# A change to a kernel

A Trainium2 kernel in raw Bass. Each change is traced through the code before it is run; then its result is given, and at the end why.

## The inputs

From the reference program:

~~~python
D_MODEL = 2048
BATCH = 1
SEQ = 512
DEPTH = 1
HEAD_DIM = 64
DIFF_HEADS = D_MODEL // 4 // (2 * HEAD_DIM)
FOX_HEADS = D_MODEL // 4 // HEAD_DIM
NSA_HEADS = D_MODEL // 2 // HEAD_DIM
NSA_GROUPS = 4
NSA_HPG = NSA_HEADS // NSA_GROUPS
CMP_BLOCK = 32
CMP_STRIDE = 16
CMP_HIDDEN = 256
SEL_BLOCK = 64
SEL_TOPK = 16
WINDOW = 512
QBLK = 128
NUM_BUCKETS = 32
MAX_DISTANCE = 128
N_GROUPS = 8
EXPERTS_PER_GROUP = 8
N_EXPERTS = N_GROUPS * EXPERTS_PER_GROUP
TOP_K_EXPERTS = 2
D_EXPERT = D_MODEL // 8
MOE_CHUNK = 128
RMS_EPS = 1e-6
NEG_INF = -1e30
SEL_FORCE = 1e4
D_IN = sum(SPLIT_SIZES)
D_MIX = DIFF_HEADS * 2 * HEAD_DIM + FOX_HEADS * HEAD_DIM + NSA_HEADS * HEAD_DIM
kernel_name = "hybrid_diff_fox_nsa_hmoe"
_drawn_inputs = setup_inputs
def setup_inputs(seed: int = 0) -> dict:
    key = jax.random.key(seed)
    ks = jax.random.split(key, 24)
    def nrm(k, shape, scale):
        return jax.random.normal(k, shape, jnp.float32) * scale
    return {
        "x": nrm(ks[0], (BATCH, SEQ, D_MODEL), 1.0),
        "ln1": 1.0 + nrm(ks[1], (DEPTH, D_MODEL), 0.02),
        "w_in": nrm(ks[2], (DEPTH, D_MODEL, D_IN), D_MODEL ** -0.5),
        "diff_lambda": nrm(ks[3], (DEPTH, 4, HEAD_DIM), 0.1),
        "diff_subln": 1.0 + nrm(ks[4], (DEPTH, 2 * HEAD_DIM), 0.02),
        "fox_bf": 1.0 + 3.0 * jax.random.uniform(ks[5], (DEPTH, FOX_HEADS), jnp.float32),
        "cmp_pos_k": nrm(ks[6], (DEPTH, CMP_BLOCK, HEAD_DIM), 0.1),
        "cmp_w1_k": nrm(ks[7], (DEPTH, CMP_BLOCK * HEAD_DIM, CMP_HIDDEN), (CMP_BLOCK * HEAD_DIM) ** -0.5),
        "cmp_w2_k": nrm(ks[8], (DEPTH, CMP_HIDDEN, HEAD_DIM), CMP_HIDDEN ** -0.5),
        "cmp_pos_v": nrm(ks[9], (DEPTH, CMP_BLOCK, HEAD_DIM), 0.1),
        "cmp_w1_v": nrm(ks[10], (DEPTH, CMP_BLOCK * HEAD_DIM, CMP_HIDDEN), (CMP_BLOCK * HEAD_DIM) ** -0.5),
        "cmp_w2_v": nrm(ks[11], (DEPTH, CMP_HIDDEN, HEAD_DIM), CMP_HIDDEN ** -0.5),
        "t5_table": nrm(ks[12], (NUM_BUCKETS, DIFF_HEADS + NSA_HEADS), 0.5),
        "w_out": nrm(ks[13], (DEPTH, D_MIX, D_MODEL), D_MIX ** -0.5),
        "ln2": 1.0 + nrm(ks[14], (DEPTH, D_MODEL), 0.02),
        "router_group_w": nrm(ks[15], (DEPTH, D_MODEL, N_GROUPS), D_MODEL ** -0.5),
        "router_group_b": nrm(ks[16], (DEPTH, N_GROUPS), 0.01),
        "router_expert_w": nrm(ks[17], (DEPTH, D_MODEL, N_EXPERTS), D_MODEL ** -0.5),
        "router_expert_b": nrm(ks[18], (DEPTH, N_EXPERTS), 0.01),
        "w_gate": nrm(ks[19], (DEPTH, N_EXPERTS, D_MODEL, D_EXPERT), D_MODEL ** -0.5),
        "w_up": nrm(ks[20], (DEPTH, N_EXPERTS, D_MODEL, D_EXPERT), D_MODEL ** -0.5),
        "w_down": nrm(ks[21], (DEPTH, N_EXPERTS, D_EXPERT, D_MODEL), D_EXPERT ** -0.5),
        "ln_f": 1.0 + nrm(ks[22], (D_MODEL,), 0.02),
    }
def setup_inputs(seed=0):
    import zlib
    import numpy as np
    out = dict(_drawn_inputs(seed))
    spreads = {}
    factors = {'diff_lambda': 8.0,
     'diff_subln': 13.616,
     'cmp_pos_k': 42.181,
     'router_group_b': 16.552,
     'router_expert_b': 27.818,
     'ln_f': 7.974,
     'cmp_w1_k': 2.998,
     'cmp_w2_k': 2.75,
     'cmp_pos_v': 4.65,
     'ln2': 5.193}
    for name, (base, spread) in spreads.items():
        noise = np.random.default_rng([zlib.crc32(name.encode()), seed]).standard_normal(out[name].shape)
        drawn = base * np.exp(spread * noise) if base else spread * noise
        out[name] = __import__('jax').numpy.asarray(drawn.astype(out[name].dtype))
    for name, factor in factors.items():
        out[name] = (out[name] * factor).astype(out[name].dtype)
    return out
~~~

## The kernel

This version passes the check below. Parts that the changes do not touch are left out, as marked.

~~~python
import math
from contextlib import ExitStack
import numpy as np
# ... lines 4 to 9 stand in the diff
ACT = mybir.ActivationFunctionType
AX_X = mybir.AxisListType.X
P = 128
D = 2048
T = 512
NT = T // P
KT = D // P
HD = 64
# ... lines 18 to 25 left out
CMP_PAD = 32
# ... lines 27 to 31 left out
N_GROUPS = 8
PER_GROUP = 8
E_ALL = N_GROUPS * PER_GROUP
D_EXPERT = D // 8
EPS = 1e-6
# ... lines 37 to 65 left out
UNITS = 4
# ... lines 67 to 69 left out
CAP = 64
# ... lines 71 to 100 left out
class Chain:
    def __init__(self, eng, sem):
        self.eng, self.sem, self.base, self.reg, self.per, self.local = eng, sem, 0, None, 0, 0
# ... lines 104 to 109 left out
    def __call__(self, ins):
        ins.then_inc(self.sem, 1)
        self.local += 1
        if self.reg is None:
            self.base, self.local = self.base + 1, 0
            self.eng.wait_ge(self.sem, self.base)
        else:
            self.eng.wait_ge(self.sem, self.reg * self.per + (self.base + self.local))
class Fence:
    def __init__(self, eng, sem):
        self.eng, self.sem = eng, sem
    def __call__(self):
        self.eng.sem_inc(self.sem, 1)
# ... lines 123 to 136 left out
LANDED_BEFORE = {"diff": {1: 16, 2: 16, 3: 16},
                 "fox": {s: 16 * (1 + UNITS) for s in (1, 2, 3)},
                 "nsa": {0: 48, **{s: 16 * (1 + 2 * UNITS) for s in (1, 2, 3)}}}
LANDED_PER = {"diff": {1: 16, 2: 16, 3: 16}, "fox": {1: 16, 2: 16, 3: 16}, "nsa": {0: 16, 1: 16, 2: 32, 3: 32}}
LANDED_END = {s: LANDED_BEFORE["nsa"][s] + UNITS * LANDED_PER["nsa"][s] for s in range(4)}
# ... lines 142 to 144 left out
def hybrid_block_moe_kernel(nc, x_in, ln1, w_in, diff_lambda, diff_subln, fox_bf, cmp_pos_k, cmp_w1_k,
# ... lines 146 to 148 left out
    with ExitStack() as ctx:
        def sb(name, shape, dt=F32):
            return ctx.enter_context(nc.sbuf_tensor(name, shape, dt))
        def psum(name, shape):
            return ctx.enter_context(nc.psum_tensor(name, shape, F32))
        def sem(name):
            return ctx.enter_context(nc.semaphore(name))
        strip_dram = nc.dram_tensor("strip_scratch", [T5_HEADS, P * STRIP], F32, kind="Internal").ap()
        negc_dram = nc.dram_tensor("negc_scratch", [FOX_HEADS, T], F32, kind="Internal").ap()
        h2_dram = nc.dram_tensor("h2_scratch", [T, D], F32, kind="Internal").ap()
# ... lines 159 to 179 stand in the diff
        negc = mix[:, :, D // 2:D].rearrange("p u (h t) -> p u h t", h=2)
        bias = region(AT0, T5_HEADS, 2 * P)
        st_q = [region(AT0 + (20 + 2 * j) * KB, T) for j in range(2)]
        st_k = region(AT0 + 24 * KB, T)
        st_v = region(AT0 + 26 * KB, NT, P)
# ... lines 185 to 194 left out
        xg = [region(RING0 - 16 * KB + 8 * KB * b, D) for b in range(2)]
        y_sb = [region(RING0 + 8 * KB * b, D) for b in range(2)]
        xT = region(RING0 + 16 * KB, KT, CAP)
        silu = region(RING0 + 20 * KB, D_EXPERT)
        hid = region(RING0 + 21 * KB, D_EXPERT)
        hidT = region(RING0 + 22 * KB, 2, CAP)
        y_rows = [[region(HT0 + (2 * b + k) * 8 * KB, D) for k in range(2)] for b in range(2)]
        out_sb = [region(RING0 + 8 * KB * b, D) for b in range(2)]
# ... lines 203 to 209 stand in the diff
        tri = consts[:, C_TRI:C_TRI + TRI_W]
        ones = consts[:, C_TRI + T:C_TRI + T + P]
# ... lines 212 to 215 left out
        at = [0]
        def tiny(*shape):
            n = int(np.prod(shape))
            a = small[:, at[0]:at[0] + n]
            at[0] += n
            if len(shape) == 1:
                return a
            names = "abcd"[:len(shape)]
            return a.rearrange(f"p ({' '.join(names)}) -> p {' '.join(names)}",
                               **{k: v for k, v in zip(names[1:], shape[1:])})
# ... lines 226 to 229 left out
        ss = tiny(NT)
        rstd = tiny(NT)
# ... lines 232 to 237 left out
        cmx = tiny(2, 2)
        rsum = tiny(2, 2)
        rinv = tiny(2, 2)
        csum = tiny(2, 2)
        coef = tiny(2, 2)
# ... lines 243 to 248 stand in the diff
        lam_sb = sb("lam_sb", [P, 4, HD])
        fg = sb("fg", [P, NT, MISC])
        fz = sb("fz", [P, 3, NT, FOX_HEADS])
        w2k_sb = sb("w2k_sb", [P, 2, 2, HD])
        w2v_sb = sb("w2v_sb", [P, 2, HD])
        kcT = sb("kcT", [P, GROUPS, CMP_PAD])
        kc_live = sb("kc_live", [P, CMP_PAD])
        vblk = region(AT0 + 52 * KB, GROUPS, 4 * HD)
        slot_i = sb("slot_i", [CAP, E_ALL], I32)
        slot_f = sb("slot_f", [CAP, 2, E_ALL])
        tok_i = sb("tok_i", [CAP, E_ALL], I32)
# ... lines 260 to 265 stand in the diff
        gl_a = region(MIX0 + 2 * KB, 2, 2, GROUPS * N_CMP)
        gl_h = region(MIX0 + 8 * KB, 2, 2, GROUPS * N_CMP)
        sq_last = region(RING0 + 16 * KB, D)
        logits = region(AT0 + 5 * KB, NT, N_GROUPS + E_ALL)
        e_log, top1, top2, cand, chosen = [region(AT0 + 6 * KB + KB // 4 + j * KB, NT, E_ALL) for j in range(5)]
        strip_sb = region(AT0 + 26 * KB, STRIP)
        negc_sb = region(AT0 + 22 * KB, T)
        S = psum("S", [P, 2, 2, T])
        PT = psum("PT", [P, 2, T])
        O = psum("O", [P, 2, 2, P])
        PJ = psum("PJ", [P, T])
# ... lines 277 to 285 left out
        landed = [sem(f"ring{s}_landed") for s in range(4)]
# ... lines 287 to 289 left out
        ms_ready, root_ready = sem("ms_ready"), sem("root_ready")
# ... lines 291 to 303 left out
                                                         sem("cmp_normed"))
        transposed, pT_copied_a, pT_copied_v = sem("transposed"), sem("pT_copied_a"), sem("pT_copied_v")
# ... lines 306 to 317 stand in the diff
                                                             sem("most_ready"), sem("dest_ready"))
        far_ready, far_stored, slots_stored, slots_in, slots_ready = (
            sem("far_ready"), sem("far_stored"), sem("slots_stored"), sem("slots_in"), sem("slots_ready"))
        xg_cleared, g_copied, s_copied = sem("xg_cleared"), sem("g_copied"), sem("s_copied")
        gathered = [sem(f"gathered{b}") for b in range(2)]
        scattered = [sem(f"scattered{b}") for b in range(2)]
# ... lines 324 to 335 left out
        w_cols = w_in[0].rearrange("(p k) n -> p k n", k=KT)
        wo_rows = w_out[0].rearrange("(c k p) n -> p c k n", p=P, k=4)
        gate_rows = w_gate[0].rearrange("e (p k) n -> p e (k n)", k=KT)
        up_rows = w_up[0].rearrange("e (p k) n -> p e (k n)", k=KT)
        down_rows = w_down[0].rearrange("e (p k) n -> p e (k n)", k=2)
# ... lines 341 to 346 stand in the diff
        @block.sync
        def _(sp):
            sp.dma_start(consts[:], table).then_inc(consts_in, 16)
            for t in range(NT):
                sp.dma_start(x_sb[:, t, :], x_rows[:, t, :]).then_inc(x_in_sem[t], 16)
# ... lines 352 to 369 left out
            def load(slot, *pieces):
                at = 0
                for col, n in pieces:
                    sp.dma_start(ring[slot][:, :, at:at + n], w_cols[:, :, bass.ds(col, n)]).then_inc(landed[slot], 16)
# ... lines 374 to 415 left out
                load_unit("nsa", u, lambda j: u * 4 + (PRE_TILES + 6 * UNITS + j - 3))
            for m in range(NT):
# ... lines 418 to 427 stand in the diff
            with nc.allow_non_contiguous_dma("router weights"):
                for dst, src in rw_w:
                    sp.dma_start(dst, src[0].rearrange("(k p) n -> p k n", p=P)).then_inc(rw_in, 16)
            def load_expert(e, b):
# ... lines 432 to 440 stand in the diff
            sp.wait_ge(h2_stored, 16 * NT)
            sp.wait_ge(logits_ready, 1)
            load_expert(1, 1)
            def expert_loads(c):
                with sp.Fori(0, PAIRS - 1) as i:
                    for b in range(2):
                        e = c * E_ALL + i * 2 + b
                        sp.wait_ge(gu_done, e + 1)
                        nxt = bass.ds(i * 2 + (b + 2), 1)
                        sp.dma_start(ex_gu[b][:, 0:1, :], gate_rows[:, nxt, :]).then_inc(gu_in[b], 16)
                        sp.dma_start(ex_gu[b][:, 1:2, :], up_rows[:, nxt, :]).then_inc(gu_in[b], 16)
# ... lines 452 to 455 left out
            sp.wait_ge(most_ready, 1)
            most = sp.value_load(most_i[0:1, 0:1], min_val=0, max_val=T)
            with sp.If(most > CAP):
                with sp.Fori(1, PASSES) as c:
# ... lines 460 to 464 left out
                    sp.dma_start(slot_i[:], slot_rows[bass.ds(c * CAP, CAP), :]).then_inc(pass_in, 16)
                    expert_loads(c)
                sp.wait_ge(down_done, E_ALL * PASSES)
                for b in range(2):
                    sp.wait_ge(scattered[b], 16 * PAIRS * PASSES)
            with sp.Else():
                sp.wait_ge(down_done, E_ALL)
                for b in range(2):
                    sp.wait_ge(scattered[b], 16 * PAIRS)
            sp.dma_start(lnf_sb, row_to_all(ln_f, 0, D)).then_inc(lnf_in, 16)
# ... lines 475 to 486 left out
        def _(pool):
            fence = Fence(pool, pool_fence)
            nc.gpsimd.memset(far_i[:], OUT_OF_RANGE).then_inc(far_ready, 1)
# ... lines 490 to 495 stand in the diff
                                        asg_i[:, j:j + 1], None,
# ... lines 497 to 527 stand in the diff
                    pool.wait_ge(s_copied, e + 1)
# ... lines 529 to 547 stand in the diff
                    pool.wait_ge(pass_ready, c)
                    expert_rows(c)
            with pool.Else():
                pool.wait_ge(most_ready, 1)
        @block.tensor
        def _(pe):
            mm = nc.tensor.matmul
            fence = Fence(pe, pe_fence)
            pe.sem_inc(transposed, CREDIT)
# ... lines 557 to 573 left out
            pe.wait_ge(landed[0], 32)
# ... lines 575 to 579 left out
            for j, slot in enumerate((1, 2, 3, 0)):
                pe.wait_ge(landed[slot], 16 if slot else 48)
# ... lines 582 to 584 left out
            def project(kind, u, j, lo, hi):
                name, slot = TILES[kind][j]
                n = len(TILES[kind])
                if lo == 0:
                    pe.wait_ge(landed[slot], u * LANDED_PER[kind][slot]
# ... lines 590 to 633 left out
            def scores(kind, u, pr, qb, par):
                for half in range(2):
                    rows = slice(half * HD, (half + 1) * HD)
                    cols = slice(qb * P, (qb + 1) * P)
# ... lines 638 to 657 left out
            def values(kind, u, pr, qb, par, n):
# ... lines 659 to 664 left out
                else:
                    for half in range(2):
                        cols = {"diff": slice(0, P), "fox": slice(half * HD, (half + 1) * HD),
# ... lines 668 to 700 left out
                values(kind, u, pr, qb, s % 2, n0 + s)
            for seg, after in SEGMENTS:
# ... lines 703 to 745 stand in the diff
                for i in range(t + 1):
                    ins = mm(Oflat[:, t * E_ALL:(t + 1) * E_ALL], tri[:, 3 * P - 1:4 * P - 1] if i == t else ones,
                             chosen[:, i, :], start=i == 0, stop=i == t)
            for i in range(NT):
                ins = mm(PT[:, 0, 0:E_ALL], ones, chosen[:, i, :], start=i == 0, stop=i == NT - 1)
# ... lines 751 to 753 left out
            def turn_gathered(e, k, b):
                pe.wait_ge(gathered[b], k * 16 + 16)
# ... lines 756 to 804 left out
            pe.wait_ge(most_ready, 1)
# ... lines 806 to 809 left out
            with pe.Else():
                pe.wait_ge(most_ready, 1)
        @block.scalar
        def _(act):
            fn = nc.scalar.activation
            act.sem_inc(exp_done, CREDIT)
            def root(of, count):
                act.wait_ge(ms_ready, count)
                fn(of, of, ACT.Sqrt).then_inc(root_ready, 1)
            Oflat = O[:].rearrange("p a b c -> p (a b c)")
            for t in range(NT):
                act.wait_ge(x_in_sem[t], 16)
                fn(h_rows[:, t, :], x_sb[:, t, :], ACT.Square, accum_out=ss[:, t:t + 1]).then_inc(row_sum, 1)
# ... lines 823 to 825 left out
                fn(h_rows[:, t, :], x_sb[:, t, :], ACT.Identity, scale=rstd[:, t:t + 1]).then_inc(rows_ready, 1)
            act.wait_ge(strip_ready, 1)
            fn(strip_sb[0:T5_HEADS, :], Oflat[0:T5_HEADS, 0:STRIP], ACT.Copy).then_inc(strip_copied, 1)
            act.wait_ge(projected, 1)
            fn(fg[:].rearrange("p t n -> p (t n)"), PJ[:, 0:NT * MISC], ACT.Copy).then_inc(staged, 1)
            act.wait_ge(staged, 1)
            fn(gates, fg[:, :, FOX_HEADS:], ACT.Exp, scale=-1.0).then_inc(g_exp, 1)
            act.wait_ge(lam_ready, 1)
            fn(lam_e, lam2, ACT.Exp).then_inc(lam_exp, 1)
            act.wait_ge(f_in, 1)
            fn(fz[:, 1], fz[:, 0], ACT.Abs).then_inc(f_exp, 1)
            act.wait_ge(f_exp, 1)
            fn(fz[:, 1], fz[:, 1], ACT.Exp, scale=-1.0).then_inc(f_exp, 1)
            act.wait_ge(f_exp, 2)
            fn(fz[:, 1], fz[:, 1], ACT.Ln, bias=1.0).then_inc(f_log, 1)
# ... lines 841 to 861 left out
            fn(negc_sb[0:FOX_HEADS, :], PT[0:FOX_HEADS, 1, :], ACT.Copy, scale=-1.0).then_inc(cum_copied_a, 1)
            act.wait_ge(gelu_in, 1)
            fn(gl_a, gl_a, ACT.Tanh, scale=math.sqrt(2 / math.pi)).then_inc(gelu_tanh, 1)
            act.wait_ge(hidden_ready, 1)
            act.wait_ge(staged, 4)
            fn(v_live, st_v, ACT.Copy).then_inc(live_v, 1)
# ... lines 868 to 880 left out
            def copy_pT(kind, qb, n):
                act.wait_ge(transposed, n + (1 + CREDIT))
                w = P if kind == "cmp" else (qb + 1) * P
                fn(pT[:, 0, 0:w], PT[:, 0, 0:w], ACT.Copy).then_inc(pT_copied_a, 1)
            def unit(seg, u, nkind, nu):
# ... lines 886 to 896 left out
                if nkind is not None:
                    act.wait_ge(outs_ready, n0 + len(steps))
                    act.wait_ge(staged, nu * len(TILES[nkind]) + (STAGED_BEFORE[nkind] + len(TILES[nkind]) + 1))
                    fn(v_live, st_v, ACT.Copy).then_inc(live_v, 1)
            for seg, after in SEGMENTS:
                with act.Fori(0, UNITS - 1) as u:
                    unit(seg, u, seg, u + 1)
# ... lines 904 to 924 stand in the diff
            fn(r_tmp[:, 4], r_tmp[:, 3], ACT.Exp).then_inc(e_exped, 1)
            def copy_xT(e):
                act.wait_ge(xg_transposed, e + 1)
                fn(xT[:, 0:KT // 2, :], PT[:, 0, :].rearrange("p (a b) -> p a b", a=KT // 2), ACT.Copy)\
                    .then_inc(xT_a, 1)
            def expert(c, i, b, last):
# ... lines 931 to 934 left out
                fn(silu[0:CAP, :], PJ[0:CAP, 0:D_EXPERT], ACT.Silu).then_inc(silu_done, 1)
# ... lines 936 to 938 left out
                act.wait_ge(scattered[b], k * 16)
# ... lines 940 to 949 left out
            act.wait_ge(most_ready, 1)
            most = act.value_load(most_i[0:1, 0:1], min_val=0, max_val=T)
            with act.If(most > CAP):
                with act.Fori(1, PASSES) as c:
                    expert_pass(c)
            with act.Else():
                act.wait_ge(most_ready, 1)
# ... lines 957 to 963 stand in the diff
            link = Chain(dve, dve_chain)
            dve.sem_inc(out_done, CREDIT)
# ... lines 966 to 968 left out
            def inverse_rms(t, count):
                v.tensor_scalar(ss[:, t:t + 1], ss[:, t:t + 1], 1.0 / D, EPS, ALU.mult, ALU.add).then_inc(ms_ready, 1)
                dve.wait_ge(root_ready, count)
                return v.reciprocal(rstd[:, t:t + 1], ss[:, t:t + 1])
            for t in range(NT):
                dve.wait_ge(row_sum, t + 1)
                inverse_rms(t, t + 1).then_inc(rstd_ready, 1)
# ... lines 976 to 978 left out
            v.tensor_reduce(lam2, otmp[:], AX_X, ALU.add).then_inc(lam_ready, 1)
            for g in range(4 * NT):
                t, j = g // 4, g % 4
                dve.wait_ge(hT_transposed, g + 1)
                v.tensor_tensor(hT[:, 4 * j:4 * j + 4, t * P:(t + 1) * P],
                                PT[:, g % 2, :].rearrange("p (a b) -> p a b", a=4),
                                bcast(ln1_sb[:, 4 * j:4 * j + 4], 2, P), ALU.mult).then_inc(hT_copied, 1)
# ... lines 986 to 991 left out
            v.tensor_tensor(fz[:, 0], fg[:, :, 0:FOX_HEADS], bcast(bf_sb, 1, NT), ALU.add).then_inc(f_in, 1)
            dve.wait_ge(f_log, 1)
            v.scalar_tensor_tensor(fz[:, 2], fz[:, 0], 0.0, fz[:, 1], ALU.min, ALU.subtract).then_inc(logf_ready, 1)
# ... lines 995 to 1011 left out
            v.tensor_copy(cq, PT[:, 0, 0:NT * FOX_HEADS].rearrange("p (t h) -> p t h", t=NT)).then_inc(cum_copied_v, 1)
# ... lines 1013 to 1018 left out
            v.tensor_tensor(gl_a, gl_a, gl_x, ALU.mult).then_inc(gelu_in, 1)
            dve.wait_ge(gelu_tanh, 1)
            link(v.scalar_tensor_tensor(gl_h, gl_a, 1.0, gl_x, ALU.add, ALU.mult))
            v.tensor_scalar(gl_h, gl_h, 0.5, None, ALU.mult).then_inc(gelu_ready, 1)
            dve.wait_ge(kc_ready, 1)
            v.tensor_copy(kcT[:, :, 0:N_CMP], S[:, 0, 1, 0:GROUPS * N_CMP].rearrange("p (g n) -> p g n", g=GROUPS))
            for half in range(2):
                for p2 in range(2):
                    r, col = (half * 2 + p2) * CMP_PAD, (p2 * 2 + half) * HD
# ... lines 1028 to 1047 left out
            def row_max(kind, u, pr, qb, par, n):
                dve.wait_ge(scores_ready, n + 1)
                W = (qb + 1) * P
                if kind == "cmp":
# ... lines 1052 to 1054 left out
                    v.tensor_tensor(sc, sc, bcast(cmx, 3, CMP_PAD), ALU.subtract).then_inc(max_ready, 1)
# ... lines 1056 to 1073 left out
                v.tensor_reduce(nmx[:, par, :], S[:, par, :, 0:W], AX_X, ALU.max, negate=True).then_inc(max_ready, 1)
            def normalise_cmp(u, qb, par, n):
# ... lines 1076 to 1082 left out
                v.tensor_tensor(pr4, pr4, bcast(ccoef, 3, CMP_PAD), ALU.mult).then_inc(cmp_normed, 1)
            def copy_pT(kind, qb, n):
                dve.wait_ge(transposed, n + (1 + CREDIT))
                if kind == "cmp":
                    dve.sem_inc(pT_copied_v, 1)
                else:
                    v.tensor_copy(pT[:, 1, 0:(qb + 1) * P], PT[:, 1, 0:(qb + 1) * P]).then_inc(pT_copied_v, 1)
# ... lines 1090 to 1129 left out
            for seg, after in SEGMENTS:
# ... lines 1131 to 1138 left out
                if seg == "fox":
# ... lines 1140 to 1142 left out
                    for t in range(NT):
                        link(v.tensor_tensor(dsq, md[:, t], md[:, t], ALU.mult))
                        link(v.tensor_reduce(dss[:, t * 4:(t + 1) * 4], dsq, AX_X, ALU.add))
                    v.tensor_scalar(dss, dss, 1.0 / (2 * HD), EPS, ALU.mult, ALU.add).then_inc(ms_ready, 1)
                    dve.wait_ge(root_ready, NT + 1)
                    link(v.reciprocal(drs, dss))
                    for t in range(NT):
# ... lines 1150 to 1175 stand in the diff
                                 bcast(rb_sb, 1, NT), ALU.add))
            g_log, e_all = logits[:, :, 0:N_GROUPS], logits[:, :, N_GROUPS:]
            g_m, g_sum, g_c, d12, ex, v1, v2, one_e, p_g, c1 = [r_tmp[:, j] for j in (0, 1, 2, 3, 4, 5, 6, 7, 8, 9)]
            def first_max(onehot, vals, best, cands, order, tmp, n):
                link(v.tensor_reduce(best, vals, AX_X, ALU.max))
# ... lines 1181 to 1186 left out
            v.tensor_tensor(g_tmp[:, 0], g_log, bcast(g_m, 2, N_GROUPS), ALU.subtract).then_inc(g_max, 1)
# ... lines 1188 to 1196 left out
            v.tensor_tensor(d12, v2, v1, ALU.subtract).then_inc(e_diff, 1)
            v.tensor_tensor(chosen, top1, top2, ALU.add).then_inc(chosen_ready, 1)
            dve.wait_ge(g_exped, 1)
            link(v.tensor_reduce(g_sum, g_tmp[:, 1], AX_X, ALU.add))
            dve.wait_ge(e_exped, 1)
            link(v.tensor_scalar(one_e, ex, 1.0, None, ALU.add))
            link(v.tensor_tensor(one_e, one_e, g_sum, ALU.mult))
            link(v.reciprocal(wts[:, 0, :], one_e))
# ... lines 1205 to 1210 stand in the diff
            for k, hot in enumerate((top1, top2)):
                link(v.tensor_tensor(e_log, hot, cand, ALU.mult))
                link(v.tensor_reduce(dest_f[:, k, :], e_log, AX_X, ALU.add))
                link(v.tensor_scalar(asg_f[:, k, :], consts[:, C_TOK:C_ALL], float(k * T), None, ALU.add))
# ... lines 1215 to 1227 left out
            def expert(c, i, b, last):
# ... lines 1229 to 1237 left out
                v.tensor_copy(hidT, Oflat[:, 0:2 * CAP].rearrange("p (a b) -> p a b", a=2)).then_inc(hidT_done, 1)
                dve.wait_ge(down_done, e + 1)
                dve.wait_ge(scattered[b], k * 16)
# ... lines 1241 to 1250 left out
            dve.wait_ge(most_ready, 1)
# ... lines 1252 to 1259 left out
            with dve.Else():
                dve.wait_ge(most_ready, 1)
            link = Chain(dve, end_chain)
            for t in range(NT):
                dve.wait_ge(y_in[t % 2], 32 * (t // 2 + 1))
                xs = x_sb[:, t, :]
                link(v.scalar_tensor_tensor(xs, y_rows[t % 2][0], wts[:, 0, t:t + 1], xs, ALU.mult, ALU.add))
                v.scalar_tensor_tensor(xs, y_rows[t % 2][1], wts[:, 1, t:t + 1], xs, ALU.mult, ALU.add)\
                    .then_inc(y_added, 1)
# ... lines 1269 to 1275 stand in the diff
                    .then_inc(f_out, 1)
_INS = ["x", "ln1", "w_in", "diff_lambda", "diff_subln", "fox_bf", "cmp_pos_k", "cmp_w1_k", "cmp_w2_k",
# ... lines 1278 to 1294 left out
~~~

## The check

Each version is built for the chip and then run in the instruction-level simulator with its race detector on. The run must end, and the outputs must be finite and agree with the reference within bounds. A version can fail by a data race, a semaphore race, a deadlock, NaN or inf, wrong values, a read of memory that it has not written, or a refusal by the build. The simulator fills memory that was never written with NaN and refuses most reads of bytes that still belong to an earlier tile.

## Change 1, to the kernel above

~~~diff
--- before.py
+++ after.py
@@ -4,6 +4,7 @@
 import concourse.bass as bass
 from concourse import mybir
 F32 = mybir.dt.float32
+F32R = mybir.dt.float32r
 I32 = mybir.dt.int32
 U32 = mybir.dt.uint32
 ALU = mybir.AluOpType
@@ -159,21 +160,32 @@
         slot_dram = nc.dram_tensor("slot_scratch", [T * E_ALL, 1], I32, kind="Internal").ap()
         y_dram = nc.dram_tensor("y_scratch", [2 * T, D], F32, kind="Internal").ap()
         KB = 256
-        arena = sb("arena", [P, 188 * KB])
-        def region(at, *shape):
+        X0, HT0, MIX0, RING0, AT0, END = 0, 32 * KB, 64 * KB, 96 * KB, 128 * KB, 188 * KB
+        arena, rounded = {}, {}
+        for name, a, b in (("x", X0, HT0), ("ht", HT0, MIX0), ("mix", MIX0, RING0), ("ring", RING0, AT0), ("at", AT0, END)):
+            place = -(-nc.sbuf_base // 32) * 32
+            arena[a, b] = sb(f"{name}_region", [P, b - a])
+            if name in ("ht", "ring", "at"):
+                rounded[a, b] = nc.alloc_sbuf_tensor_at(f"{name}_rounded", [P, b - a], F32R, offset=place)
+        def region(at, *shape, memory=arena):
             n = int(np.prod(shape))
-            flat = arena[:, at:at + n]
+            (a, whole), = [(a, t) for (a, b), t in memory.items() if a <= at and at + n <= b]
+            flat = whole[:, at - a:at - a + n]
             if len(shape) == 1:
                 return flat
             names = "abcd"[:len(shape)]
             return flat.rearrange(f"p ({' '.join(names)}) -> p {' '.join(names)}",
                                   **{k: v for k, v in zip(names[1:], shape[1:])})
-        X0, HT0, MIX0, RING0, AT0 = 0, 32 * KB, 64 * KB, 96 * KB, 128 * KB
         x_sb = region(X0, NT, D)
         hT = region(HT0, KT, T)
         mix = region(MIX0, NT, D)
         ring = [region(RING0 + s * 8 * KB, KT, P) for s in range(4)]
         ring_out = [region(RING0 + s * 8 * KB, 4, T) for s in range(4)]
+        wo_high = [region(AT0 + (44 + s * 8) * KB, 4, T) for s in range(2)]
+        wo_high_r = [region(AT0 + (44 + s * 8) * KB, 4, T, memory=rounded) for s in range(2)]
+        wo_low_r = [region(RING0 + s * 8 * KB, 4, T, memory=rounded) for s in range(4)]
+        mixT_high_r = region(HT0, KT, T, memory=rounded)
+        mixT_low_r = region(AT0 + 12 * KB, KT, T, memory=rounded)
         h_rows = region(MIX0, NT, D)
         kv2 = region(MIX0, 2 * GROUPS, T)
         flat_kv = region(MIX0 + 16 * KB, 2, KT, GROUPS, N_CMP)
@@ -203,7 +215,7 @@
         lnf_sb = region(RING0 + 24 * KB, D)
         h2_rows = mix
         ln2_sb = region(RING0 + 0 * KB, D)
-        sq = region(RING0 + 8 * KB, D)
+        sq = [region(AT0 + (5 + 2 * j) * KB, T) for j in range(3)]
         rw_sb = region(AT0 + 0 * KB, KT, N_GROUPS + E_ALL)
         consts = sb("consts", [P, C_ALL])
         ident = consts[:, C_IDENT:C_IDENT + P]
@@ -243,6 +255,7 @@
         ccoef = tiny(2, 2)
         dss = tiny(NT * DIFF_HEADS)
         drs = tiny(NT * DIFF_HEADS)
+        ss2 = tiny(NT, NT)
         rb_sb = tiny(N_GROUPS + E_ALL)
         wts = tiny(2, NT)
         tab_sb = sb("tab_sb", [BUCKETS + 1, T5_HEADS])
@@ -260,6 +273,7 @@
         g_idx = [sb(f"g_idx{b}", [CAP, 1], I32) for b in range(2)]
         s_idx = [sb(f"s_idx{b}", [CAP, 1], I32) for b in range(2)]
         most_i = sb("most_i", [P, 1], I32)
+        count_i = sb("count_i", [P, E_ALL], I32)
         dest_i = sb("dest_i", [P, 2 * NT], I32)
         asg_i = sb("asg_i", [P, 2 * NT], I32)
         gl_x = region(MIX0, 2, 2, GROUPS * N_CMP)
@@ -306,12 +320,11 @@
         outs_ready, out_done = sem("outs_ready"), sem("out_done")
         mix_ready, mix_transposed, mix_copied_a, mix_copied_v = (sem("mix_ready"), sem("mix_transposed"),
                                                                  sem("mix_copied_a"), sem("mix_copied_v"))
+        wo_rounded, wo_split = sem("wo_rounded"), sem("wo_split")
         wo_used, wo_ready, wo_added = sem("wo_used"), sem("wo_ready"), sem("wo_added")
         ln2_in, rw_in = sem("ln2_in"), sem("rw_in")
-        row2_sum, rstd2_ready, rows2_scaled, rows2_ready = (sem("row2_sum"), sem("rstd2_ready"),
-                                                            sem("rows2_scaled"), sem("rows2_ready"))
-        h2_stored, h2_transposed, h2_copied_a, h2_copied_v = (sem("h2_stored"), sem("h2_transposed"),
-                                                              sem("h2_copied_a"), sem("h2_copied_v"))
+        row2_sum, rows2_ready = sem("row2_sum"), sem("rows2_ready")
+        h2_stored, h2_transposed, h2_copied = sem("h2_stored"), sem("h2_transposed"), sem("h2_copied")
         logits_ready, g_max, g_exped, e_diff, e_exped = (sem("logits_ready"), sem("g_max"), sem("g_exped"),
                                                          sem("e_diff"), sem("e_exped"))
         chosen_ready, ranks_ready, most_ready, dest_ready = (sem("chosen_ready"), sem("ranks_ready"),
@@ -341,6 +354,11 @@
         x_rows = x_in[0].rearrange("(t p) d -> p t d", p=P)
         out_rows = out[0].rearrange("(t p) d -> p t d", p=P)
         slot_rows = slot_dram.rearrange("(r e) a -> r (e a)", e=E_ALL)
+        def wo_wait(eng, m, c):
+            if c < 3:
+                eng.wait_ge(wo_used, 3 * m + c + 1)
+            else:
+                eng.wait_ge(wo_ready, NT * (m + 1))
         def row_to_all(ap, offset, n):
             return bass.AP(ap.tensor, offset, [[0, P], [1, n]])
         block = ctx.enter_context(nc.Block())
@@ -418,10 +436,8 @@
                 for c in range(4):
                     if m == 0:
                         sp.wait_ge(projected, ALL_TILES - 3 + c)
-                    elif c < 3:
-                        sp.wait_ge(wo_used, 3 * (m - 1) + c + 1)
                     else:
-                        sp.wait_ge(wo_ready, NT * m)
+                        wo_wait(sp, m - 1, c)
                     sp.dma_start(ring_out[c], wo_rows[:, c, :, m * T:(m + 1) * T]).then_inc(landed[c], 16)
             sp.wait_ge(out_done, ALL_STEPS + CREDIT)
             rw_w = [(rw_sb[:, :, 0:N_GROUPS], router_group_w), (rw_sb[:, :, N_GROUPS:], router_expert_w)]
@@ -432,9 +448,9 @@
                 sp.dma_start(ex_gu[b][:, 0, :], gate_rows[:, e, :]).then_inc(gu_in[b], 16)
                 sp.dma_start(ex_gu[b][:, 1, :], up_rows[:, e, :]).then_inc(gu_in[b], 16)
                 sp.dma_start(ex_down[b].rearrange("p k n -> p (k n)"), down_rows[:, e, :]).then_inc(down_in[b], 16)
-            load_expert(0, 0)
             sp.wait_ge(wo_ready, NT * NT)
             sp.dma_start(ln2_sb, row_to_all(ln2, 0, D)).then_inc(ln2_in, 16)
+            load_expert(0, 0)
             for t in range(NT):
                 sp.wait_ge(rows2_ready, t + 1)
                 sp.dma_start(h2_dram[t * P:(t + 1) * P, :], h2_rows[:, t, :]).then_inc(h2_stored, 16)
@@ -490,6 +506,12 @@
             pool.wait_ge(far_ready, 1)
             pool.dma_start(slot_dram.rearrange("(p n) a -> p (n a)", p=P), far_i[:]).then_inc(far_stored, 16)
             pool.wait_ge(far_stored, 16)
+            pool.wait_ge(h2_stored, 16 * NT)
+            pool.wait_ge(h2_copied, 4 * NT)
+            for b in range(2):
+                ins = nc.gpsimd.memset(xg[b][0:CAP, :], 0.0)
+            ins.then_inc(xg_cleared, 1)
+            pool.wait_ge(xg_cleared, 1)
             pool.wait_ge(dest_ready, 1)
             for j in range(2 * NT):
                 pool.indirect_dma_start(slot_dram, bass.IndirectOffsetOnAxis(ap=dest_i[:, j:j + 1].bitcast(U32), axis=0),
@@ -497,31 +519,36 @@
                                         bounds_check=T * E_ALL - 1, oob_is_err=False).then_inc(slots_stored, 16)
             pool.wait_ge(slots_stored, 16 * 2 * NT)
             pool.dma_start(slot_i[:], slot_rows[0:CAP, :]).then_inc(slots_in, 16)
-            pool.wait_ge(h2_stored, 16 * NT)
-            pool.wait_ge(h2_copied_v, NT * NT // 2)
-            pool.wait_ge(h2_copied_a, NT * NT // 2)
-            for b in range(2):
-                ins = nc.gpsimd.memset(xg[b][0:CAP, :], 0.0)
-            ins.then_inc(xg_cleared, 1)
-            pool.wait_ge(xg_cleared, 1)
             def gather(col, count, b):
                 pool.wait_ge(gathered[b], count * 16)
                 fence()
                 nc.gpsimd.tensor_copy(g_idx[b][:], tok_i[:, col]).then_inc(g_copied, 1)
-            def start_gather(total, b):
+            def by_rows(col, c, send):
+                count = pool.value_load(count_i[0:1, col], min_val=0, max_val=T)
+                with pool.If(count > c * CAP + CAP // 2):
+                    send(CAP)
+                with pool.Else():
+                    send(CAP // 2)
+            def start_gather(col, c, total, b):
                 pool.wait_ge(g_copied, total)
                 fence()
-                pool.indirect_dma_start(xg[b][0:CAP, :], None, h2_dram,
-                                        bass.IndirectOffsetOnAxis(ap=g_idx[b][:].bitcast(U32), axis=0),
-                                        bounds_check=T - 1, oob_is_err=False).then_inc(gathered[b], 16)
+                by_rows(col, c, lambda n: pool.indirect_dma_start(
+                    xg[b][0:n, :], None, h2_dram,
+                    bass.IndirectOffsetOnAxis(ap=g_idx[b][0:n, :].bitcast(U32), axis=0),
+                    bounds_check=T - 1, oob_is_err=False).then_inc(gathered[b], 16))
+            def start_scatter(col, c, b):
+                by_rows(col, c, lambda n: pool.indirect_dma_start(
+                    y_dram, bass.IndirectOffsetOnAxis(ap=s_idx[b][0:n, :].bitcast(U32), axis=0),
+                    y_sb[b][0:n, :], None, bounds_check=2 * T - 1, oob_is_err=False).then_inc(scattered[b], 16))
             def pair(c, i, last):
                 for b in range(2):
                     e = c * E_ALL + i * 2 + b
                     k = c * PAIRS + i
                     if not (last and b == 1):
-                        gather(bass.ds(i * 2 + b + 1, 1), k + b, 1 - b)
+                        nxt = bass.ds(i * 2 + (b + 1), 1)
+                        gather(nxt, k + b, 1 - b)
                         pool.wait_ge(xg_transposed, e)
-                        start_gather(e + 2, 1 - b)
+                        start_gather(nxt, c, e + 2, 1 - b)
                     pool.wait_ge(scattered[b], k * 16)
                     fence()
                     nc.gpsimd.tensor_copy(s_idx[b][:], slot_i[:, bass.ds(i * 2 + b, 1)]).then_inc(s_copied, 1)
@@ -529,19 +556,17 @@
                     pool.wait_ge(y_a, e + 1)
                     pool.wait_ge(y_v, e + 1)
                     fence()
-                    pool.indirect_dma_start(y_dram, bass.IndirectOffsetOnAxis(ap=s_idx[b][:].bitcast(U32), axis=0),
-                                            y_sb[b][0:CAP, :], None,
-                                            bounds_check=2 * T - 1, oob_is_err=False).then_inc(scattered[b], 16)
+                    start_scatter(bass.ds(i * 2 + b, 1), c, b)
             def expert_rows(c):
                 gather(bass.ds(0, 1), c * PAIRS, 0)
                 pool.wait_ge(xg_transposed, c * E_ALL)
-                start_gather(c * E_ALL + 1, 0)
+                start_gather(bass.ds(0, 1), c, c * E_ALL + 1, 0)
                 with pool.Fori(0, PAIRS - 1) as i:
                     pair(c, i, False)
                 pair(c, PAIRS - 1, True)
             pool.wait_ge(slots_ready, 1)
+            pool.wait_ge(most_ready, 1)
             expert_rows(0)
-            pool.wait_ge(most_ready, 1)
             most = pool.value_load(most_i[0:1, 0:1], min_val=0, max_val=T)
             with pool.If(most > CAP):
                 with pool.Fori(1, PASSES) as c:
@@ -703,43 +728,47 @@
                 with pe.Fori(0, UNITS - 1) as u:
                     unit(seg, u, seg, u + 1)
                 unit(seg, UNITS - 1, after, 0)
-            def turn_rows(rows, stride_rows, done, signal, copied):
-                for t in range(NT):
-                    pe.wait_ge(done, t + 1)
-                    for j in range(4):
-                        g = 4 * t + j
-                        if g >= 2:
-                            pe.wait_ge(copied[g % 2], g // 2)
-                        for i in range(4):
-                            k = 4 * j + i
-                            ins = nc.tensor.transpose(PT[:, g % 2, i * P:(i + 1) * P],
-                                                      rows[:, t, k * P:(k + 1) * P], ident)
-                        ins.then_inc(signal, 1)
-            turn_rows(mix, P, mix_ready, mix_transposed, (mix_copied_a, mix_copied_v))
-            pe.wait_ge(mix_copied_a, 2 * NT)
-            pe.wait_ge(mix_copied_v, 2 * NT)
+            def turn_tile(rows, t, signal, copied):
+                for j in range(4):
+                    g = 4 * t + j
+                    if g >= 4:
+                        pe.wait_ge(copied, g - 3)
+                    for i in range(4):
+                        k = 4 * j + i
+                        ins = nc.tensor.transpose(S[:, g // 2 % 2, g % 2, i * P:(i + 1) * P],
+                                                  rows[:, t, k * P:(k + 1) * P], ident)
+                    ins.then_inc(signal, 1)
+            pe.wait_ge(mix_ready, 1)
+            for t in range(NT):
+                turn_tile(mix, t, mix_transposed, mix_copied_v)
+            pe.wait_ge(mix_copied_v, 4 * NT)
             for m in range(NT):
                 for c in range(4):
-                    pe.wait_ge(landed[c], LANDED_END[c] + 16 * (m + 1))
+                    pe.wait_ge(wo_split, 4 * m + c + 1)
+                    w_hi, w_lo = wo_high_r[c % 2], wo_low_r[c]
                     for t in range(NT):
                         if c == 0 and m >= 1:
                             pe.wait_ge(wo_added, NT * (m - 1) + t + 1)
                         for i in range(4):
-                            ins = mm(S[:, t // 2, t % 2, :], hT[:, 4 * c + i, t * P:(t + 1) * P],
-                                     ring_out[c][:, i, :], start=c == 0 and i == 0, stop=c == 3 and i == 3)
+                            for n, (a, b) in enumerate(((mixT_high_r, w_hi), (mixT_high_r, w_lo), (mixT_low_r, w_hi))):
+                                ins = mm(S[:, t // 2, t % 2, :], a[:, 4 * c + i, t * P:(t + 1) * P],
+                                         b[:, i, :], start=c == 0 and i == 0 and n == 0,
+                                         stop=c == 3 and i == 3 and n == 2)
                         if c == 3:
                             ins.then_inc(wo_ready, 1)
                     if c < 3:
                         ins.then_inc(wo_used, 1)
-            turn_rows(h2_rows, P, rows2_ready, h2_transposed, (h2_copied_a, h2_copied_v))
-            pe.wait_ge(h2_copied_a, 2 * NT)
-            pe.wait_ge(h2_copied_v, 2 * NT)
+            R = N_GROUPS + E_ALL
             pe.wait_ge(rw_in, 32)
-            R = N_GROUPS + E_ALL
-            for t in range(NT):
-                for k in range(KT):
-                    ins = mm(PJ[:, t * R:(t + 1) * R], hT[:, k, t * P:(t + 1) * P], rw_sb[:, k, :],
-                             start=k == 0, stop=k == KT - 1)
+            for t in range(NT + 1):
+                if t < NT:
+                    pe.wait_ge(rows2_ready, t + 1)
+                    turn_tile(h2_rows, t, h2_transposed, h2_copied)
+                if t > 0:
+                    pe.wait_ge(h2_copied, 4 * t)
+                    for k in range(KT):
+                        ins = mm(PJ[:, (t - 1) * R:t * R], hT[:, k, (t - 1) * P:t * P], rw_sb[:, k, :],
+                                 start=k == 0, stop=k == KT - 1)
             ins.then_inc(logits_ready, 1)
             pe.wait_ge(chosen_ready, 1)
             for t in range(NT):
@@ -904,21 +933,34 @@
                 unit(seg, UNITS - 1, after, 0)
                 if seg == "fox":
                     root(dss, NT + 1)
-            def copy_turned(signal, copied):
-                for g in range(0, 4 * NT, 2):
-                    t, j = g // 4, g % 4
-                    act.wait_ge(signal, g + 1)
-                    fn(hT[:, 4 * j:4 * j + 4, t * P:(t + 1) * P],
-                       PT[:, 0, :].rearrange("p (a b) -> p a b", a=4), ACT.Copy).then_inc(copied, 1)
-            copy_turned(mix_transposed, mix_copied_a)
-            for t in range(NT):
-                act.wait_ge(wo_added, NT * (NT - 1) + t + 1)
-                fn(sq, x_sb[:, t, :], ACT.Square, accum_out=ss[:, t:t + 1]).then_inc(row2_sum, 1)
-                act.wait_ge(row2_sum, t + 1)
-                root(ss[:, t:t + 1], NT + 1 + t + 1)
-                act.wait_ge(rstd2_ready, t + 1)
-                fn(h2_rows[:, t, :], x_sb[:, t, :], ACT.Identity, scale=rstd[:, t:t + 1]).then_inc(rows2_scaled, 1)
-            copy_turned(h2_transposed, h2_copied_a)
+            for g in range(4 * NT):
+                t, j = g // 4, g % 4
+                act.wait_ge(mix_transposed, g + 1)
+                fn(mixT_high_r[:, 4 * j:4 * j + 4, t * P:(t + 1) * P],
+                   S[:, g // 2 % 2, g % 2, :].rearrange("p (a b) -> p a b", a=4), ACT.Copy).then_inc(mix_copied_a, 1)
+            def round_wo(n):
+                act.wait_ge(landed[n % 4], LANDED_END[n % 4] + 16 * (n // 4 + 1))
+                if n >= 2:
+                    wo_wait(act, (n - 2) // 4, (n - 2) % 4)
+                fn(wo_high_r[n % 2], ring_out[n % 4], ACT.Copy).then_inc(wo_rounded, 1)
+            for n in range(5):
+                round_wo(n)
+            for m in range(NT):
+                for t in range(NT):
+                    act.wait_ge(wo_added, NT * m + t + 1)
+                    n = NT * m + t
+                    if n >= 3:
+                        act.wait_ge(row2_sum, n - 2)
+                    fn(sq[n % 3], x_sb[:, t, m * T:(m + 1) * T], ACT.Square, accum_out=ss2[:, t, m:m + 1])\
+                        .then_inc(row2_sum, 1)
+                for n in range(4 * m + 5, min(4 * m + 9, 4 * NT)):
+                    round_wo(n)
+            root(ss, NT + 2)
+            for g in range(4 * NT):
+                t, j = g // 4, g % 4
+                act.wait_ge(h2_transposed, g + 1)
+                fn(hT[:, 4 * j:4 * j + 4, t * P:(t + 1) * P],
+                   S[:, g // 2 % 2, g % 2, :].rearrange("p (a b) -> p a b", a=4), ACT.Copy).then_inc(h2_copied, 1)
             act.wait_ge(g_max, 1)
             fn(g_tmp[:, 1], g_tmp[:, 0], ACT.Exp).then_inc(g_exped, 1)
             act.wait_ge(e_diff, 1)
@@ -957,7 +999,7 @@
             for t in range(NT):
                 act.wait_ge(y_added, t + 1)
                 fn(sq_last, x_sb[:, t, :], ACT.Square, accum_out=ss[:, t:t + 1]).then_inc(f_sum, 1)
-                root(ss[:, t:t + 1], 2 * NT + 1 + t + 1)
+                root(ss[:, t:t + 1], NT + 3 + t)
         @block.vector
         def _(dve):
             v = nc.vector
@@ -1150,26 +1192,35 @@
                         link(v.tensor_tensor(md[:, t], md[:, t], bcast(drs[:, t * 4:(t + 1) * 4], 2, 2 * HD), ALU.mult))
                         link(v.tensor_tensor(md[:, t], md[:, t], bcast(subln_sb, 1, DIFF_HEADS), ALU.mult))
             dve.wait_ge(out_done, ALL_STEPS + CREDIT)
-            dve.sem_inc(mix_ready, NT)
-            def copy_turned(signal, copied):
-                for g in range(1, 4 * NT, 2):
-                    t, j = g // 4, g % 4
-                    dve.wait_ge(signal, g + 1)
-                    v.tensor_copy(hT[:, 4 * j:4 * j + 4, t * P:(t + 1) * P],
-                                  PT[:, 1, :].rearrange("p (a b) -> p a b", a=4)).then_inc(copied, 1)
-            copy_turned(mix_transposed, mix_copied_v)
+            dve.sem_inc(mix_ready, 1)
+            for g in range(4 * NT):
+                t, j = g // 4, g % 4
+                dve.wait_ge(mix_copied_a, g + 1)
+                cols = (slice(None), slice(4 * j, 4 * j + 4), slice(t * P, (t + 1) * P))
+                v.tensor_tensor(mixT_low_r[cols], S[:, g // 2 % 2, g % 2, :].rearrange("p (a b) -> p a b", a=4), mixT_high_r[cols].bitcast(F32),
+                                ALU.subtract).then_inc(mix_copied_v, 1)
+            def split_wo(n):
+                dve.wait_ge(wo_rounded, n + 1)
+                v.tensor_tensor(wo_low_r[n % 4], ring_out[n % 4], wo_high_r[n % 2].bitcast(F32), ALU.subtract)\
+                 .then_inc(wo_split, 1)
+            for n in range(5):
+                split_wo(n)
             for m in range(NT):
                 for t in range(NT):
                     dve.wait_ge(wo_ready, NT * m + t + 1)
                     xs = x_sb[:, t, m * T:(m + 1) * T]
                     v.tensor_tensor(xs, xs, S[:, t // 2, t % 2, :], ALU.add).then_inc(wo_added, 1)
+                for n in range(4 * m + 5, min(4 * m + 9, 4 * NT)):
+                    split_wo(n)
+            dve.wait_ge(row2_sum, NT * NT)
+            link(v.tensor_reduce(ss, ss2, AX_X, ALU.add))
+            v.tensor_scalar(ss, ss, 1.0 / D, EPS, ALU.mult, ALU.add).then_inc(ms_ready, 1)
+            dve.wait_ge(root_ready, NT + 2)
+            link(v.reciprocal(rstd, ss))
             dve.wait_ge(ln2_in, 16)
             for t in range(NT):
-                dve.wait_ge(row2_sum, t + 1)
-                inverse_rms(t, NT + 1 + t + 1).then_inc(rstd2_ready, 1)
-                dve.wait_ge(rows2_scaled, t + 1)
-                v.tensor_tensor(h2_rows[:, t, :], h2_rows[:, t, :], ln2_sb, ALU.mult).then_inc(rows2_ready, 1)
-            copy_turned(h2_transposed, h2_copied_v)
+                v.scalar_tensor_tensor(h2_rows[:, t, :], x_sb[:, t, :], rstd[:, t:t + 1], ln2_sb, ALU.mult, ALU.mult)\
+                 .then_inc(rows2_ready, 1)
             dve.wait_ge(logits_ready, 1)
             R = N_GROUPS + E_ALL
             link(v.tensor_tensor(logits, PJ[:, 0:NT * R].rearrange("p (t r) -> p t r", t=NT),
@@ -1205,6 +1256,7 @@
             link(v.tensor_tensor(wts[:, 1, :], wts[:, 0, :], ex, ALU.mult))
             dve.wait_ge(ranks_ready, 1)
             link(v.tensor_reduce(p_g[:, 0:1], PT[:, 0, 0:E_ALL], AX_X, ALU.max))
+            v.tensor_copy(count_i[:], PT[:, 0, 0:E_ALL])
             v.tensor_copy(most_i[:], p_g[:, 0:1]).then_inc(most_ready, 1)
             link(v.scalar_tensor_tensor(cand, Oflat[:, 0:NT * E_ALL].rearrange("p (t e) -> p t e", t=NT),
                                         float(E_ALL), bcast(iota, 1, NT), ALU.mult, ALU.add))
@@ -1269,7 +1321,7 @@
             dve.wait_ge(lnf_in, 16)
             for t in range(NT):
                 dve.wait_ge(f_sum, t + 1)
-                link(inverse_rms(t, 2 * NT + 1 + t + 1))
+                link(inverse_rms(t, NT + 3 + t))
                 if t >= 2:
                     dve.wait_ge(out_stored[t % 2], 16 * (t // 2))
                 v.scalar_tensor_tensor(out_sb[t % 2], x_sb[:, t, :], rstd[:, t:t + 1], lnf_sb, ALU.mult, ALU.mult)\
~~~

### Trace

1. Hunks in order.
 - F32R alias added.
 - The arena splits into five tensors, x, ht, mix, ring and at. The ht, ring and at tensors get F32R twins at the same addresses. `region` now looks its tensor up. New views: wo_high(_r) at AT0+44..60 KB, wo_low_r on the ring, mixT_high_r on HT0, mixT_low_r at AT0+12..44 KB.
 - `sq` becomes three 2 KB buffers at AT0+5..11 KB.
 - `ss2` takes 16 floats of `small`; `count_i` is 256 B.
 - Semaphores: wo_rounded and wo_split are new, rstd2_ready and rows2_scaled are gone, and the h2 copy counters are merged.
 - Sync: `wo_wait`, and `load_expert(0, 0)` moves behind `wo_ready`.
 - Pool: the xg clear moves earlier, and gathers and scatters take 64 or 32 rows by `count_i`.
 - PE: transposes go to the four S banks, there are three F32R products per output block, and router matmuls are interleaved.
 - ACT and DVE: high and low splits, per-block squares, one root, and renumbered root counts.

2. Twin addresses. `place = -(-nc.sbuf_base // 32) * 32` is taken just before each `sb(...)`, so each twin covers its own tensor if the allocator aligns to 32. Every printed region lies in one piece: flat_kv is 3968 floats from MIX0+16 KB, which ends before RING0; xg ends at RING0; vblk ends at AT0+56 KB; wo_high[1] ends exactly at END. The regions of lines 185 to 194 and the width of `small` are left out. Nothing printed contradicts them.

3. Operand legality. Does every F32R matmul operand have an F32R writer? mixT_high_r is written by `fn(mixT_high_r[...], S..., ACT.Copy)`. mixT_low_r and wo_low_r come from `v.tensor_tensor`, and wo_high_r from ACT. Both matmul operands are F32R, and the output is one S bank of 512 fp32. DVE reads one PSUM and one SBUF input, or two SBUF inputs that both start at partition 0. The start flag is set only at c=0, i=0, n=0, and stop at c=3, i=3, n=2. Dropping low times low leaves a second-order error, so the values should hold.

4. Mix transposes. For g=0..3, PE writes banks 0..3 after `mix_ready` 1, which DVE raises after `out_done` reaches its end. At g=4 it waits `mix_copied_v` 1, and at g=15 it waits 12, which is the subtraction of g=11, the same bank 3. DVE waits `mix_copied_a` g+1, so ACT and DVE never read one bank together. The old contents of hT were read by earlier PE projections, and matmuls complete in program order before the transpose signal. PE waits 16 before the products.

5. What lies under mixT_low and wo_high? AT0+12..28 KB held bias and staging, and 52..56 KB held vblk. Their attention readers precede the last `out_done` or PE's first transpose signal, and ACT's own `v_live` copies are earlier on its queue. The DMA that could have landed there is `load_expert(0, 0)`, and it now follows `sp.wait_ge(wo_ready, NT * NT)`. rw_sb occupies AT0..4.5 KB, below sq.

6. Split pipeline by hand. ACT rounds n=0 and 1 freely, n=2 after `wo_used` 1, n=3 after 2, n=4 after 3. Landed for n=4 (slot 0, m=1) needs `wo_used` 1. PE at m=0, c=3 needs `wo_split` 4, which n=3 supplies, so `wo_ready` reaches 4. DVE adds four, ACT squares four, then n=5 waits `wo_ready` 4. n=6 needs `wo_used` 4 (m=1, c=0), whose split is n=4 and whose adds are done. n=7 needs 5 and n=8 needs 6. PE at m=1, c=3 needs split 8, which n=7 supplies. The last batch is n=13..15 after m=2, and m=3 gives an empty range. No cycle appears.

7. Can a buffer be overwritten early in that pipeline? wo_high[n%2] is rewritten only after PE used n, and PE had waited for DVE's split of n. A ring slot is reloaded after `wo_wait(sp, m - 1, c)`, by which point ACT, DVE and PE have finished it. The in-place split writes over its own elements at equal addresses, and PE waits on `wo_split`.

8. Squares. sq[n%3] at n=3 waits `row2_sum` 1, which is square 0; at n=15 it waits 13, square 12. All 16 entries of ss2 are written, and DVE waits 16 before reducing [P,4,4] to [P,4]. Each square reads the block whose add it waited for, while DVE adds to other blocks. logits and e_log overlap sq, but only after that wait.

9. Root counts. The start uses 1..4, fox uses 5, the new one is NT+2=6, and the end uses NT+3+t = 7..10, with the same numbers on ACT and DVE. ms_ready is raised once for each.

10. Second norm and router. DVE writes h2_rows into mix, whose transposes ended long before. ln2_sb lands in ring slot 0 after the final `wo_ready`. PE at t=0 waits `rows2_ready` 1, which DVE raises after its last S read. Tile 1 waits `h2_copied` 1..4. At t=4 only `pe.wait_ge(h2_copied, 16)` and the last router group run. PJ groups run one after another, so a start clears the bits of finished groups only and their data stay. ACT overwrites hT after PE and DVE finished mixT_high.

11. Pool clear. xg lies over mix rows 2 and 3. The clear waits `h2_stored` 64 for the DMA reads and `h2_copied` 16 for PE's reads. `dest_ready` depends on neither the pool nor xg, so moving it cannot block.

12. Counts. Who orders `v.tensor_copy(count_i[:], ...)`, which has no increment? The next DVE instruction increments `most_ready`. The VectorE queue is strict FIFO, so the increment on that later instruction covers the copy before it as well; what the Trainium skill calls unsafe is a direct read without a semaphore, whereas the pool waits on `most_ready` before `expert_rows(0)`. The PT read precedes PE's expert transposes through `dest_ready` and the gather.

13. Row choice. In pass c an expert holds count - 64c live slots, and at most 32 when `count > c * CAP + CAP // 2` is false, so 32 rows suffice. Gather uses the column of the next expert (`nxt`), scatter that of the current one. Rows 32..63 of xg hold zeros or older finite rows, and their y rows are not scattered. Both branches add 16, so `gathered` and `scattered` keep their totals. Loads are bounded by T. Sixteen value loads with nested Ifs use pool registers; how these are freed is not printed.

14. Weighing. No fault was found. The riskiest new access is the low half written into mixT_low_r at AT0+12 KB, where expert weights used to be prefetched; it is closed by the moved `load_expert(0, 0)` after `wo_ready`. What remains is unseen: the width of `small`, hidden regions, and registers. The forecast is a pass.

Verdict before the run: it passes the check (chance of passing: 82 in 100).

### Result

The version passed the check.

## Why change 1 passed

A near version was refused by the build:

~~~text
AssertionError: SBUF tensor arena_r_49 offset=16481 not aligned to 32
  line 1340, in kernel: hybrid_block_moe_kernel(nc, *args, out)
  line 165, in hybrid_block_moe_kernel: arena_r = nc.alloc_sbuf_tensor_at("arena_r", [P, 188 * KB], F32R, offset=arena_at)
~~~

From that version to this one (the hunks that bear on the fault; 3 others are left out):

~~~diff
--- before.py
+++ after.py
@@ -161,10 +161,15 @@
         y_dram = nc.dram_tensor("y_scratch", [2 * T, D], F32, kind="Internal").ap()
         KB = 256
-        arena_at = nc.sbuf_base
-        arena = sb("arena", [P, 188 * KB])
-        arena_r = nc.alloc_sbuf_tensor_at("arena_r", [P, 188 * KB], F32R, offset=arena_at)
-        def region(at, *shape, memory=None):
+        X0, HT0, MIX0, RING0, AT0, END = 0, 32 * KB, 64 * KB, 96 * KB, 128 * KB, 188 * KB
+        arena, rounded = {}, {}
+        for name, a, b in (("x", X0, HT0), ("ht", HT0, MIX0), ("mix", MIX0, RING0), ("ring", RING0, AT0), ("at", AT0, END)):
+            place = -(-nc.sbuf_base // 32) * 32
+            arena[a, b] = sb(f"{name}_region", [P, b - a])
+            if name in ("ht", "ring", "at"):
+                rounded[a, b] = nc.alloc_sbuf_tensor_at(f"{name}_rounded", [P, b - a], F32R, offset=place)
+        def region(at, *shape, memory=arena):
             n = int(np.prod(shape))
-            flat = (memory or arena)[:, at:at + n]
+            (a, whole), = [(a, t) for (a, b), t in memory.items() if a <= at and at + n <= b]
+            flat = whole[:, at - a:at - a + n]
             if len(shape) == 1:
                 return flat
~~~

The easiest thing to break is the address of the F32R twins. A twin is placed by hand over an F32 tensor, and `nc.sbuf_base` need not be a multiple of 32. The near version took `arena_at = nc.sbuf_base` and passed it on; the builder refused `arena_r` with offset 16481, which is 32 * 515 + 1. The deciding rule, alignment to 32, comes from the message. The Trainium skill's own rule for an operand's start is only the element size.

The passing version computes `place = -(-nc.sbuf_base // 32) * 32` before each `sb(...)`. For a base of 16481 that gives 16512 = 32 * 516. The same line must also match where the allocator puts the F32 tensor. Otherwise `ring_out` and `wo_low_r` of one slot would address different bytes. The allocator's rounding is not printed; correct outputs make agreement likely. DVE reads `ring_out` and writes `wo_low_r` over the same slot in place, so a shifted twin could overwrite elements not yet read.

The near diff also splits the arena, and three of its hunks are left out. Whether the single arena would have failed once aligned was not run.

The low-times-low product is dropped, which costs precision only and passed the bounds.

On a chip. No chip run of this version is shown, and a pass in the simulator leaves that open.

The trace in hindsight. The forecast was right. Step 2 decided it: it quoted `place` and made the twin's position depend on alignment to 32, though "if the allocator aligns to 32" was an assumption. Step 14 ranked the low half written into `mixT_low_r` at AT0+12 KB as the riskiest new access, not the address of the twins. The result settles, for the build and simulator, the doubts over the width of `small`, the hidden regions and the pool's registers. Those doubts in steps 2 and 13 rested on left-out lines, as did step 11's claim about `dest_ready` in part.

To carry over. When a change lays a second tensor by hand over an allocated one, check that the computed offset meets the builder's alignment and equals the address the allocator gives the first tensor.
